# Strassen output sums shortened, and the second layer's query product moved ahead of its key/value product, with the transposes re-timed

A Trainium2 kernel in Tile, reviewed for correctness before it was run.

## The reference

~~~python
import math
import jax, jax.numpy as jnp
from jax import lax
import numpy as np
D_MODEL = 2048
BATCH = 1
SEQ = 512
DEPTH = 2
HEAD_DIM = 128
N_HEADS_A = D_MODEL // HEAD_DIM
N_KV_A = 4
ROT_DIM = HEAD_DIM // 4
IDX_HEADS = 16
IDX_DIM = 64
IDX_ROT = IDX_DIM // 4
TOPK_MAX = 256
N_HEADS_B = D_MODEL // HEAD_DIM
N_KV_B = 4
BLOCK_Q = 128
PLE_DIM = 256
ROPE_THETA = 500000.0
LN_EPS = 1e-5
N_A_LAYERS = DEPTH // 2
N_B_LAYERS = DEPTH - N_A_LAYERS
ALPHA = (2.0 * DEPTH) ** 0.25
BETA = (8.0 * DEPTH) ** -0.25
WIDTH_A = N_HEADS_A * HEAD_DIM
KVW_A = N_KV_A * HEAD_DIM
SPLITS_A = tuple(int(c) for c in np.cumsum([WIDTH_A, KVW_A, KVW_A, WIDTH_A, IDX_HEADS * IDX_DIM, IDX_DIM]))
COLS_A = WIDTH_A + 2 * KVW_A + WIDTH_A + IDX_HEADS * IDX_DIM + IDX_DIM + IDX_HEADS
WIDTH_B = N_HEADS_B * HEAD_DIM
KVW_B = N_KV_B * HEAD_DIM
kernel_name = "yoco_dsa_stickbreaking_deepnorm_ple"
def layer_norm(x, g, b):
    xf = x.astype(jnp.float32)
    mu = jnp.mean(xf, axis=-1, keepdims=True)
    var = jnp.mean(jnp.square(xf - mu), axis=-1, keepdims=True)
    y = (xf - mu) * lax.rsqrt(var + LN_EPS) * g.astype(jnp.float32) + b.astype(jnp.float32)
    return y.astype(x.dtype)
def partial_rope(x, positions, rot_dim):
    half = rot_dim // 2
    inv = 1.0 / (ROPE_THETA ** (jnp.arange(half, dtype=jnp.float32) / half))
    ang = positions.astype(jnp.float32)[..., None] * inv
    cos = jnp.cos(ang)[:, :, None, :]
    sin = jnp.sin(ang)[:, :, None, :]
    xr = x[..., :rot_dim].astype(jnp.float32)
    x1, x2 = xr[..., :half], xr[..., half:]
    rot = jnp.concatenate([x1 * cos - x2 * sin, x1 * sin + x2 * cos], axis=-1)
    return jnp.concatenate([rot.astype(x.dtype), x[..., rot_dim:]], axis=-1)
def to_blocks(a):
    b, s = a.shape[0], a.shape[1]
    return jnp.swapaxes(a.reshape((b, s // BLOCK_Q, BLOCK_Q) + a.shape[2:]), 0, 1)
def from_blocks(a):
    a = jnp.swapaxes(a, 0, 1)
    return a.reshape((a.shape[0], a.shape[1] * a.shape[2]) + a.shape[3:])
def mixer_a(x, w_in, w_o, positions):
    b, s, _ = x.shape
    proj = x @ w_in
    q, k, v, gate, iq, ik, iw = jnp.split(proj, SPLITS_A, axis=-1)
    q = partial_rope(q.reshape(b, s, N_HEADS_A, HEAD_DIM), positions, ROT_DIM)
    k = partial_rope(k.reshape(b, s, N_KV_A, HEAD_DIM), positions, ROT_DIM)
    v = v.reshape(b, s, N_KV_A, HEAD_DIM)
    iq = partial_rope(iq.reshape(b, s, IDX_HEADS, IDX_DIM), positions, IDX_ROT)
    ik = partial_rope(ik.reshape(b, s, 1, IDX_DIM), positions, IDX_ROT)[:, :, 0, :]
    n_sel = min(TOPK_MAX, s // 4)
    groups = N_HEADS_A // N_KV_A
    key_pos = jnp.arange(s, dtype=jnp.int32)
    idx_scale = (IDX_DIM ** -0.5) * (IDX_HEADS ** -0.5)
    starts = jnp.arange(s // BLOCK_Q, dtype=jnp.int32) * BLOCK_Q
    def block_fn(args):
        qb, iqb, iwb, start = args
        t = start + jnp.arange(BLOCK_Q, dtype=jnp.int32)
        dots = jnp.einsum('bqhd,bsd->bqhs', iqb, ik).astype(jnp.float32)
        iscore = jnp.einsum('bqhs,bqh->bqs', jax.nn.relu(dots), iwb.astype(jnp.float32)) * idx_scale
        causal = key_pos[None, :] <= t[:, None]
        iscore = jnp.where(causal[None], iscore, -jnp.inf)
        _, idx = lax.top_k(iscore, n_sel)
        ksel = jax.vmap(lambda kk, ii: kk[ii])(k, idx)
        vsel = jax.vmap(lambda vv, ii: vv[ii])(v, idx)
        qg = qb.reshape(b, BLOCK_Q, N_KV_A, groups, HEAD_DIM)
        logits = jnp.einsum('bqngd,bqknd->bqngk', qg, ksel).astype(jnp.float32) * (HEAD_DIM ** -0.5)
        valid = idx <= t[None, :, None]
        logits = jnp.where(valid[:, :, None, None, :], logits, -jnp.inf)
        wts = jax.nn.softmax(logits, axis=-1).astype(v.dtype)
        o = jnp.einsum('bqngk,bqknd->bqngd', wts, vsel)
        return o.reshape(b, BLOCK_Q, WIDTH_A)
    o = from_blocks(lax.map(block_fn, (to_blocks(q), to_blocks(iq), to_blocks(iw), starts)))
    return (o * jax.nn.silu(gate)) @ w_o
def shared_kv(x, w_kv):
    b, s, _ = x.shape
    k, v = jnp.split(x @ w_kv, [KVW_B], axis=-1)
    return k.reshape(b, s, N_KV_B, HEAD_DIM), v.reshape(b, s, N_KV_B, HEAD_DIM)
def mixer_b(x, w_in, w_o, k, v):
    b, s, _ = x.shape
    q, gate = jnp.split(x @ w_in, [WIDTH_B], axis=-1)
    q = q.reshape(b, s, N_HEADS_B, HEAD_DIM)
    groups = N_HEADS_B // N_KV_B
    key_pos = jnp.arange(s, dtype=jnp.int32)
    starts = jnp.arange(s // BLOCK_Q, dtype=jnp.int32) * BLOCK_Q
    def block_fn(args):
        qb, start = args
        t = start + jnp.arange(BLOCK_Q, dtype=jnp.int32)
        qg = qb.reshape(b, BLOCK_Q, N_KV_B, groups, HEAD_DIM)
        z = jnp.einsum('bqngd,bsnd->bngqs', qg, k).astype(jnp.float32) * (HEAD_DIM ** -0.5)
        strict = key_pos[None, :] < t[:, None]
        log_om = jnp.where(strict, -jax.nn.softplus(z), 0.0)
        suffix = lax.cumsum(log_om, axis=log_om.ndim - 1, reverse=True) - log_om
        a = jnp.where(strict, jnp.exp(jax.nn.log_sigmoid(z) + suffix), 0.0)
        o = jnp.einsum('bngqs,bsnd->bqngd', a.astype(v.dtype), v)
        return o.reshape(b, BLOCK_Q, WIDTH_B)
    o = from_blocks(lax.map(block_fn, (to_blocks(q), starts)))
    return (o * jax.nn.silu(gate)) @ w_o
def per_layer_embed(x, p_i, w_p, w_g):
    return (p_i @ w_p) * jax.nn.sigmoid(x @ w_g)
def setup_inputs(seed: int = 0) -> dict:
    key = jax.random.key(seed)
    ks = jax.random.split(key, 12)
    nrm = jax.random.normal
    x = nrm(ks[0], (BATCH, SEQ, D_MODEL), jnp.float32)
    p = nrm(ks[1], (DEPTH, BATCH, SEQ, PLE_DIM), jnp.float32)
    positions = jnp.broadcast_to(jnp.arange(SEQ, dtype=jnp.int32)[None, :], (BATCH, SEQ))
    w_in_a = nrm(ks[2], (N_A_LAYERS, D_MODEL, COLS_A), jnp.float32) * D_MODEL ** -0.5
    w_o_a = nrm(ks[3], (N_A_LAYERS, WIDTH_A, D_MODEL), jnp.float32) * (WIDTH_A ** -0.5 * BETA)
    w_kv_b = nrm(ks[4], (D_MODEL, 2 * KVW_B), jnp.float32) * D_MODEL ** -0.5
    w_in_b = nrm(ks[5], (N_B_LAYERS, D_MODEL, 2 * WIDTH_B), jnp.float32) * D_MODEL ** -0.5
    w_o_b = nrm(ks[6], (N_B_LAYERS, WIDTH_B, D_MODEL), jnp.float32) * (WIDTH_B ** -0.5 * BETA)
    ln_g = 1.0 + 0.02 * nrm(ks[7], (DEPTH, D_MODEL), jnp.float32)
    ln_b = 0.02 * nrm(ks[8], (DEPTH, D_MODEL), jnp.float32)
    w_ple = nrm(ks[9], (DEPTH, PLE_DIM, D_MODEL), jnp.float32) * PLE_DIM ** -0.5
    w_ple_gate = nrm(ks[10], (DEPTH, D_MODEL, D_MODEL), jnp.float32) * D_MODEL ** -0.5
    return {"x": x, "p": p, "positions": positions, "w_in_a": w_in_a, "w_o_a": w_o_a,
            "w_kv_b": w_kv_b, "w_in_b": w_in_b, "w_o_b": w_o_b, "ln_g": ln_g, "ln_b": ln_b,
            "w_ple": w_ple, "w_ple_gate": w_ple_gate}
def reference(x, p, positions, w_in_a, w_o_a, w_kv_b, w_in_b, w_o_b, ln_g, ln_b, w_ple, w_ple_gate):
    k_sh, v_sh = None, None
    for i in range(DEPTH):
        if i < N_A_LAYERS:
            h = mixer_a(x, w_in_a[i], w_o_a[i], positions)
        else:
            if i == N_A_LAYERS:
                k_sh, v_sh = shared_kv(x, w_kv_b)
            j = i - N_A_LAYERS
            h = mixer_b(x, w_in_b[j], w_o_b[j], k_sh, v_sh)
        x = layer_norm(ALPHA * x + h, ln_g[i], ln_b[i])
        x = x + per_layer_embed(x, p[i], w_ple[i], w_ple_gate[i])
    return x
_drawn_inputs = setup_inputs
def setup_inputs(seed=0):
    import zlib
    import numpy as np
    out = dict(_drawn_inputs(seed))
    spreads = {}
    factors = {}
    for name, (base, spread) in spreads.items():
        noise = np.random.default_rng([zlib.crc32(name.encode()), seed]).standard_normal(out[name].shape)
        drawn = base * np.exp(spread * noise) if base else spread * noise
        out[name] = __import__('jax').numpy.asarray(drawn.astype(out[name].dtype))
    for name, factor in factors.items():
        out[name] = (out[name] * factor).astype(out[name].dtype)
    return out
~~~

## The kernel before

This version passed the check below.

Parts that the change does not touch are left out, as marked.

~~~python
import math
from collections import deque
from contextlib import ExitStack
import concourse.bass as bass
import concourse.tile as tile
from concourse import mybir
from concourse._compat import with_exitstack
from concourse.masks import make_identity
F32 = mybir.dt.float32
F32R = mybir.dt.float32r
I32 = mybir.dt.int32
AF = mybir.ActivationFunctionType
ALU = mybir.AluOpType
PSUM = bass.MemoryType.PSUM
DRAM = bass.MemoryType.DRAM
T = 512
H = T // 2
D = 2048
NK = D // 128
NSEL = 128
ALPHA = 4.0 ** 0.25
HSCALE = 128.0 ** -0.5
FILL = -3.0e38
GONE = -3.4e38
MASK = -1.0e30
C_Q, C_K, C_V, C_G, C_IQ, C_IK = 0, 2048, 2560, 3072, 5120, 6144
# ... lines 27 to 31 left out
TWO_PI_PARTS = []
# ... lines 33 to 75 left out
):
# ... lines 77 to 101 left out
    top = ctx.enter_context(tc.tile_pool(name="top", bufs=1))
    ctx.enter_context(tc.tile_pool(name="edge", bufs=1, side="right")).tile([128, 24], F32, name="edge")
    dram = ctx.enter_context(tc.tile_pool(name="dram", bufs=1, space=DRAM))
    psum = ctx.enter_context(tc.tile_pool(name="psum", bufs=1, space=PSUM))
    ctx.enter_context(tc.manual_schedule(engines={nc.tensor.engine}))
    shift = [0]
    def bank(i, name="ps"):
        return psum.tile([128, 512], F32, name=name, tag=f"bank{(i + shift[0]) % 8}")
# ... lines 110 to 116 left out
    ident = top.tile([128, 128], F32, name="ident")
    make_identity(nc, ident)
    lnc = top.tile([128, 2, 2, NK], F32, name="lnc")
    neg = top.tile([128, 128], F32R, name="neg")
    tri = top.tile([128, 128], F32R, name="tri")
    XH = [top.tile([128, T], F32R, name=f"xh{k}") for k in range(NK)]
    XL = [top.tile([128, T], F32R, name=f"xl{k}") for k in range(NK)]
    F = [top.tile([128, 4, T], F32, name=f"f{c}") for c in range(4)]
# ... lines 125 to 149 left out
    def next_raw():
        while sent[0] < len(units) and len(raws) < (6 if homes and sent[0] in kv_units else 2 if sent[0] == 3 else 4 if 5 < sent[0] < 24 else 3):
# ... lines 152 to 156 left out
            else:
                raw = top.tile([128, 2, 512], F32, name="raw", tag="raw", bufs=3)
# ... lines 159 to 190 left out
    class Ahead:
        def __init__(self, items, n):
            self.items, self.n, self.waiting, self.rest = items, n, deque(), 0
        def prime(self):
            while len(self.waiting) < self.n:
# ... lines 196 to 200 left out
        def __next__(self):
            self.prime()
            if self.rest:
                self.rest -= 1
                return self.waiting.popleft()
            it = next(self.items, None)
            if it is not None:
                self.waiting.append(it)
            return self.waiting.popleft()
    class Fed:
        def __init__(self, ahead):
            self.items, self.waiting = ahead.items, ahead.waiting
            self.count = len(self.waiting)
        def push(self):
# ... lines 215 to 218 left out
        def __next__(self):
            return self.waiting.popleft()
    def weight_parts():
        return tuple(top.tile([128, 512], F32R, name=n, tag=n, bufs=3) for n in ("wh", "wl"))
# ... lines 223 to 303 left out
    PAIRED = [(c, k) for k in range(4) for c in (0, 1)] + [(c, k) for c in (0, 1) for k in range(4, 8)]
# ... lines 305 to 344 left out
    def one():
        paced(bg.popleft())
    def pumped_at(gen, when):
        for i, _ in enumerate(gen):
            if bg and i in when:
# ... lines 350 to 359 left out
    def strassen_items(widths, wp, places=None):
        units = [n for n in widths for _ in range(NK // 2)]
        made = [0]
        def prepare(n):
# ... lines 364 to 368 left out
            st = places[(made[0] - 1) // 8 * 2 + made[0] % 2] if places else wp.tile([128, 4 * H], F32, name="st", tag="st", bufs=2)
# ... lines 370 to 374 left out
        for u, n in enumerate(units, 1):
# ... lines 376 to 380 left out
            for j in range(rows):
                wh = top.tile([128, 512], F32R, name="wh", tag="wh", bufs=3)
                wl = top.tile([128, 512], F32R, name="wl", tag="wl", bufs=3)
                sh = wp.tile([128, 4, 128], F32R, name="sh", tag="sh", bufs=3)
                sl = wp.tile([128, 4, 128], F32R, name="sl", tag="sl", bufs=3)
# ... lines 386 to 393 left out
    def added_items(src, columns, places, wp, sent_ahead):
# ... lines 395 to 410 left out
        for u in range(n):
# ... lines 412 to 416 left out
            for j in range(2):
                wh = top.tile([128, 512], F32R, name="wh", tag="wh", bufs=3)
                wl = top.tile([128, 512], F32R, name="wl", tag="wl", bufs=3)
                sh = wp.tile([128, 4, 128], F32R, name="sh", tag="sh", bufs=3)
                sl = wp.tile([128, 4, 128], F32R, name="sl", tag="sl", bufs=3)
# ... lines 422 to 428 left out
    def kv_items(room, first, later, third=None):
# ... lines 430 to 434 left out
        def parts(src):
# ... lines 436 to 440 left out
            else:
                pair = [
                    room[1].tile([128, 4, 128], F32R, name=n, tag=n, bufs=3).rearrange("p a n -> p (a n)")
# ... lines 444 to 451 left out
        for _ in range(2 if third is None else 0):
            st = room[1].tile([128, 4 * H], F32, name="st", tag="st", bufs=2)
# ... lines 454 to 471 left out
        for k in range(8):
            three = ready
            for n, src in enumerate(three):
                if n == 2 and k < 7:
                    ready = sums()
                yield parts(src)
    def gemm_quarters(items, products):
        for k in range(NK // 2):
            for get, outs in products:
# ... lines 481 to 490 left out
    def gemm_s(items, C3, M):
        rows = M[0].shape[1]
        for k in range(NK // 2):
            b11, t1 = ((XH[k][:, s], XL[k][:, s]) for s in (slice(0, H), slice(H, T)))
            if C3[k][0].shape[1] == 4:
                t1 = tuple(part[:, 3] for part in C3[k])
            b21, b22 = ((XH[k + 8][:, s], XL[k + 8][:, s]) for s in (slice(0, H), slice(H, T)))
            t2, t3, t4 = ((C3[k][0][:, i], C3[k][1][:, i]) for i in range(3))
            for j in range(rows):
                pinned[0] = True
                a11, a22, a12, s1, s2, s3, s4 = next(items)
                pinned[0] = False
                terms = ((a11, b11), (a12, b21), (s2, t2), (s3, t3), (s1, t1), (s4, b22), (a22, t4))
                for i, (a, b) in enumerate(terms):
                    first, final = (j == 0, j == 1) if rows == 2 else (i % 2 == 0, i % 2 == 1 or i == 6)
                    mm3(M[i][:, j], a, b, k == 0 and first, k == NK // 2 - 1 and final)
                    yield
    def quarter(x, i, j0=0, rows=2):
        j = j0 + rows * (i % 2 == 0)
        t = H * (i in (1, 2))
        return x[:, j : j + rows, t : t + H]
    def combine_added(M, dst, u):
        m1, m2, m6, m7, m5, m3, m4 = M
        c11, c22, c12, c21 = (dst(i) for i in range(4))
        pinned[0] = True
        act.activation(u, m1, AF.Copy)
        act.activation(c21, m7, AF.Copy)
        act.activation(c22, m5, AF.Copy)
        dve.tensor_tensor(c11, m2, u, ALU.add)
        dve.tensor_tensor(u, m6, u, ALU.subtract)
        pinned[0] = False
        paced(dve.tensor_tensor, c12, m3, c22, ALU.subtract)
        return [
            lambda: dve.tensor_tensor(c22, c22, c21, ALU.subtract),
            lambda: dve.tensor_tensor(c21, c21, m4, ALU.add),
            lambda: dve.tensor_tensor(c12, c12, u, ALU.subtract),
            lambda: dve.tensor_tensor(c21, u, c21, ALU.subtract),
            lambda: dve.tensor_tensor(c22, c22, u, ALU.add),
        ]
    def combine(wp, M, dst, u=None):
        m1, m2, m6, m7, m5, m3, m4 = M
        if u is None:
            u = wp.tile([128, 2, H], F32, name="u", tag="u", bufs=1)
        u = u[:, : m1.shape[1]]
        c11, c22, c12, c21 = (dst(i) for i in range(4))
        pinned[0] = True
        act.activation(u, m1, AF.Copy)
        act.activation(c21, m7, AF.Copy)
        act.activation(c22, m5, AF.Copy)
        dve.tensor_tensor(c11, m2, u, ALU.add)
        dve.tensor_tensor(u, m6, u, ALU.add)
        pinned[0] = False
        def onto(c):
            dve.tensor_tensor(c, c, u, ALU.add)
        paced(dve.tensor_tensor, c12, m3, c22, ALU.add)
        return [
            lambda: dve.tensor_tensor(c22, c22, c21, ALU.add),
            lambda: dve.tensor_tensor(c21, c21, m4, ALU.subtract),
            *(lambda c=c: onto(c) for c in (c12, c21, c22)),
        ]
    def combine_onto(uv, M, x, z=None):
        m1, m2, m6, m7, m5, m3, m4 = M
        u, v, w = (uv[:, n : n + 2] for n in (0, 2, 4))
        z = u if z is None else z
        c11, c22, c12, c21 = (quarter(x, i) for i in range(4))
        pinned[0] = True
        act.activation(u, m1, AF.Copy)
        dve.scalar_tensor_tensor(c11, c11, ALPHA, m2, ALU.mult, ALU.add)
        act.activation(v, m7, AF.Copy)
        dve.tensor_tensor(w, m6, u, ALU.add)
        dve.tensor_tensor(c11, c11, u, ALU.add)
        act.activation(z, m5, AF.Copy)
        dve.scalar_tensor_tensor(c12, c12, ALPHA, m3, ALU.mult, ALU.add)
        dve.scalar_tensor_tensor(c21, c21, ALPHA, m4, ALU.mult, ALU.subtract)
        pinned[0] = False
        return [
            lambda: dve.tensor_tensor(v, v, w, ALU.add),
            lambda: dve.tensor_tensor(w, w, z, ALU.add),
            lambda: dve.tensor_tensor(c21, c21, v, ALU.add),
            lambda: dve.tensor_tensor(v, v, z, ALU.add),
            lambda: dve.tensor_tensor(c12, c12, w, ALU.add),
            lambda: dve.scalar_tensor_tensor(c22, c22, ALPHA, v, ALU.mult, ALU.add),
        ]
    def combine_last(wp, M, dst):
        m1, m2, m6, m7, m5, m3, m4 = M
        u = wp.tile([128, 2, H], F32, name="u", tag="u", bufs=1)
        c11, c22, c12, c21 = (dst(i) for i in range(4))
        pinned[0] = True
        act.activation(u, m1, AF.Copy)
# ... lines 580 to 607 left out
    def c3_tiles(wp, k):
        big = wp.tile([128, 6 * k, H], F32R, name=f"c{k}")
        spots.extend(big[:, 2 * n : 2 * n + 2].rearrange("p a t -> p (a t)") for n in range(3 * k))
        return [(big[:, n : n + 3], big[:, n + 3 : n + 6]) for n in range(0, 6 * k, 6)]
    PAIRS = [n for k in range(8) for n in (k, k + 8)]
# ... lines 613 to 634 left out
    PARTS = [512, 512, 512, 256, 256]
    LAST_PARTS = [512, 512, 512, 256, 128, 128]
    BLOCKS = (
# ... lines 638 to 644 left out
    SEVENS = (1, 2)
    def add_finish(layer, w_o):
# ... lines 647 to 649 left out
        for c in range(4):
            add_job(w_ple[layer], c * 512, nk=2)
        units.extend((w_ple_gate[layer], 2 * k, 2 * k + 1, BLOCKS[layer][c][0] * 128, 512) for c, k in PAIRED)
        if layer:
            for i in range(2, len(LAST_PARTS)):
                add_job(w_ple_gate[layer], sum(LAST_PARTS[:i]), LAST_PARTS[i], strassen=i < 5)
        else:
            for i in (2, 3, 4):
                add_job(w_ple_gate[layer], (BLOCKS[layer][i][0] * 128,), PARTS[i], strassen=i == 4)
    add_finish(0, w_o_a)
    kv_rows = w_kv_b.rearrange("(k p) (a n) -> k p a n", p=128, a=2)
    for n, k in enumerate((*range(8, NK), *range(8), *PAIRS)):
        kv_units[len(units)] = n
        units.append((kv_rows[k],))
    query_rows = w_in_b[:, :1024].rearrange("(k p) (a n) -> k p a n", p=128, a=2)
    for n, k in enumerate((*range(8, NK), *range(8), *PAIRS), 32):
        kv_units[len(units)] = n
        units.append((query_rows[k],))
    for g in (2, 3):
        add_job(w_in_b, g * 512, strassen=True)
    x2 = dram.tile([D, T], F32, name="x2")
    held = [dram.tile([128, 4, T], F32, name=f"held{i}") for i in range(2)]
    add_restored(w_in_b, D, x2)
    for g in range(1, 4):
        add_job(w_in_b, D + g * 512)
    add_finish(1, w_o_b)
    copies = []
# ... lines 677 to 683 left out
    def restored_items(between, by=dve, put=bg.extend):
        for k, n in ((0, 6), (4, 2)):
            yield from plain_items([(512, n)])
            raw = next_raw()
            put([lambda raw=raw, k=k: restore(raw, k, by) for k in range(k, k + 4)])
            if k:
                between()
        yield from plain_items([(512, 8)])
    def rope_tables(wk, Ct, St, inv, sgn, posf):
        ang = wk.tile([128, T], F32, name="ang", tag="ang", bufs=2)
        kk = wk.tile([128, T], F32, name="kk", tag="kk", bufs=2)
# ... lines 695 to 714 left out
    turned_keys = [dram.tile([128, 4, 128], F32, name=f"kd{g}") for g in range(4)]
    def by_token(x):
        return x.rearrange("p (t a i) -> p a t i", t=4, a=4)
    def by_place(x):
        return x.rearrange("p (a t i) -> p a t i", t=4, a=4)
    def turn_blocks(blocks, src):
        out = blocks.rearrange("p b (t i) -> p b t i", t=4)
        dve.transpose(out, src.rearrange("p t (b j) -> p b t j", b=4))
    def returned(held, blocks, rows):
        nc.sync.dma_start(held, blocks)
        for b in range(4):
# ... lines 726 to 733 left out
    ss = tc.tile_pool
    pa_ = ExitStack()
    pa = pa_.enter_context(ss(name="pa", bufs=1))
    am = [pa.tile([128, 128 * (i + 1)], F32, name=f"am{i}") for i in range(4)]
    pq_ = ExitStack()
    pq = pq_.enter_context(ss(name="pq", bufs=1))
    Cq = pq.tile([128, T], F32, name="Cq")
    Sq = pq.tile([128, T], F32, name="Sq")
    flat = [f.rearrange("p a (h t) -> p (a h) t", h=2) for f in F]
    SUMS = [tuple(f[:, k] for f in flat[1:]) for k in range(8)]
    T1 = [[f[:, k] for k in range(8)] for f in (flat[0], flat[3])]
    CA = []
    swapped = []
    held_t1 = dram.tile([128, 4, T], F32, name="heldt1")
    waiting = deque()
    held_g = {g: dram.tile([128, 4, T], F32, name=f"heldg{g}") for g in (1, 2)}
    held_q = [dram.tile([128, 4, T], F32, name=f"heldq{g}") for g in range(3)]
# ... lines 751 to 756 left out
    keys = ip.tile([128, 2, T], F32, name="ik")
    rls = ip.tile([128, 3, T], F32, name="rl")
    x_places.extend((keys, rls[:, 0:2]))
    Ci = ip.tile([128, T], F32, name="Ci")
    Si = ip.tile([128, T], F32, name="Si")
    B1 = ip.tile([128, T], F32R, name="B1")
    B2 = ip.tile([128, T], F32R, name="B2")
    iws = ip.tile([128, 4, 16], F32, name="iws")
    stacks = {}
    rc = ip.tile([128, 32], F32, name="rc")[:, :4]
    posi = Si.bitcast(I32)
    posf = ip.tile([128, T], F32, name="posf")
    LATE = T - NSEL
    late = slice(NSEL, T)
    def index_piece(c, j, rw):
        sa = ip.tile([128, LATE], F32R, name=f"sa{c}{j}")
        sb = ip.tile([128, LATE], F32R, name=f"sb{c}{j}")
        stacks[8 * c + 2 * j], stacks[8 * c + 2 * j + 1] = sa, sb
        def turn():
            sw = ip.tile([128, LATE], F32, name="isw", tag="isw", bufs=2)
# ... lines 777 to 786 left out
    def index_chunk(c, banks):
        for j in range(4):
            rw = ip.tile([128, LATE], F32, name="irw", tag="irw", bufs=6)
            act.activation(rw, banks[j], AF.Copy)
            index_piece(c, j, rw)
    def signs():
        trf = ip.tile([128, 128], F32, name="trf")
# ... lines 794 to 837 left out
    def topk(i):
        w = 128 * (i + 1)
        wk = pq.tile([128, T], F32, name="wk", tag="wk", bufs=1)[:, :w]
        m8 = pq.tile([128, 8], F32, name="m8", tag="m8", bufs=2)
        def first():
            dve.max(m8, am[i])
            dve.match_replace(wk, m8, am[i], GONE)
        def more():
            dve.max(m8, wk)
            dve.match_replace(wk, m8, wk, GONE)
# ... lines 848 to 873 left out
    def turned_rows(packed, back, view=lambda x: x, table=lambda x: x):
        sw = pq.tile([128, T], F32, name="sw", tag="sw", bufs=1)
# ... lines 876 to 886 left out
    def packed_rows():
        return pq.tile([128, T], F32, name="rp", tag="rp", bufs=1)
# ... lines 889 to 915 left out
    ca = pc_.enter_context(ss(name="ca", bufs=1, side="right")).tile([128, 48, H], F32R, name="ca")
    CA.extend([ca[:, 16 * i + 8 * part : 16 * i + 8 * part + 8] for part in range(2)] for i in range(3))
    sp = pc_.enter_context(ss(name="spa", bufs=1, side="right"))
    u, t3, t4 = (sp.tile([128, 2, T], F32, name=n) for n in ("u", "t3", "t4"))
# ... lines 920 to 927 left out
    def pair(first, name):
        return [bank((first + j) % 8, name) for j in range(2)]
    def half(row, t):
        return lambda k: (XH[k + row][:, t : t + H], XL[k + row][:, t : t + H])
    def summed(i):
        return lambda k: tuple(part[:, k] for part in CA[i])
    gemm = pumped(queries(2, (7, 0, 1, 2)), 3)
# ... lines 935 to 961 left out
    for j in range(2):
        paced(act.activation, c22[:, j], m7[j], AF.Copy)
    m6, m5, m3 = pair(3, "m6"), pair(5, "m5"), pair(7, "m3")
    gemm = gemm_quarters(kv, ((summed(0), m6), (half(0, H), m5), (half(8, H), m3)))
    for j in range(2):
        steps(gemm, 8)
        paced(act.activation, u[:, j], m1[j], AF.Copy)
        paced(dve.tensor_tensor, c11[:, j], c11[:, j], m1[j], ALU.add)
    steps(gemm, 42 - 16)
    def rest_items():
        yield from restored_items(lambda: None, act, lambda some: waiting.extendleft(reversed(some)))
        yield from plain_items([(512, NK)])
    two = [flat[0][:, 4 * n : 4 * n + 4].rearrange("p a t -> p (a t)") for n in range(2)]
    pinned[0] = True
    third, fourth = (t.rearrange("p a t -> p (a t)") for t in (t3, t4))
    places = [two[n % 2] for n in range(7)] + [(third, fourth, two[1], two[0])[n % 4] for n in range(14)] + [two[1], third, fourth]
    added = added_items(w_in_a, (C_G + 512, C_G + 1024, C_Q + 1536), places, sp, range(7, 21))
    items = Ahead(added, 2).prime()
    pinned[0] = False
    steps(gemm, 2)
    for j in range(2):
        paced(dve.tensor_tensor, u[:, j], u[:, j], m6[j], ALU.add)
    steps(gemm, 2)
    for j in range(2):
        paced(act.activation, c12[:, j], m5[j], AF.Copy)
    run(gemm)
    for j in range(2):
        paced(act.activation, t3[:, j], m3[j], AF.Copy)
    for out, more in ((c21, c22), (c22, c12), (c12, t3), (c12, u), (c21, u), (c22, u)):
        bg.append(lambda out=out, more=more: dve.tensor_tensor(out, out, more, ALU.add))
    homes.clear()
    KP = packed_rows()
    def key_rows(g, rows=slice(0, 128)):
        return Kf[rows, :, g * 128 : (g + 1) * 128]
    def key_turns(g):
        blocks = sp.tile([128, 4, 128], F32, name="kx", tag="kx", bufs=2)
        paced(turn_blocks, blocks, key_rows(g))
        yield
        yield from returned(
            turned_keys[g], blocks, lambda b: key_rows(g, slice(32 * b, 32 * b + 32)) if b else KP[32 * g : 32 * g + 32]
        )
    gated_sums = ca.rearrange("p (i s k) t -> p i s k t", i=3, s=2)
    C3A = [tuple(gated_sums[:, :, part, k] for part in range(2)) for k in range(8)]
    PUMPS = (
# ... lines 1006 to 1009 left out
    for n, g in enumerate((1, 2, 3)):
        M = product_banks(1 - n)
        gemm = pumped_at(gemm_s(items, C3A, M), PUMPS[n])
        if n == 1:
            bg.extend(rounds[2:])
            steps(gemm, 6)
            for k in range(4):
                turns = key_turns(k)
                for ahead in (5, 13, 2, 2, 2, 1):
                    next(turns, None)
                    steps(gemm, ahead)
        if n == 2:
            bg.extend(turned_rows(KP, lambda g: key_rows(g, slice(0, 32)), by_place, by_token))
        if n == 2:
            steps(gemm, 84)
# ... lines 1025 to 1027 left out
        if n < 2:
            bg.extend(combine_added(M, lambda i: quarter(F[3], i), u[:, :, 0:H]))
            bg.extend(lambda j=j: act.activation(F[3][:, j], F[3][:, j], AF.Silu) for j in range(4))
            bg.append(lambda g=g: nc.gpsimd.dma_start(held_g[g], F[3]))
    nc.gpsimd.dma_start(F[0][:, 2:4], held_q[0][:, 2:4])
    items = Ahead(rest_items(), 2).prime()
    spare_u = pq.tile([128, T], F32, name="wk", tag="wk", bufs=1).rearrange("p (j t) -> p j t", j=2)
    late = deque(combine_added(M, lambda i: quarter(F[3], i), spare_u))
    pc_.close()
    pkv_ = ExitStack()
    pkv = pkv_.enter_context(ss(name="pkv", bufs=1, side="right"))
    K = [tuple(pkv.tile([128, T], F32R, name=f"k{s}{g}") for s in "hl") for g in range(4)]
    V = [tuple(pkv.tile([128, 512], F32R, name=f"v{s}{t}") for s in "hl") for t in range(4)]
    shift[0] = 6
    def split_query(g, h):
        q = tuple(pkv.tile([128, T], F32R, name=f"q{s}", tag=f"q{s}", bufs=4) for s in "hl")
        split(*q, F[g][:, h])
        return q
    def split_value(t):
        split(*V[t], Vf[:, t])
    def split_key(g):
        split(*(by_token(k) for k in K[g]), key_rows(g).rearrange("p a (t i) -> p a t i", t=4))
    rows = packed_rows()
    turns = turned_rows(rows, lambda h: F[3][0:32, h])
    def pack_rows():
        for h in range(4):
            nc.gpsimd.dma_start(rows[32 * h : 32 * h + 32], F[3][0:32, h])
    Q = {}
    pb_ = ExitStack()
    pb = pb_.enter_context(ss(name="pb", bufs=1))
    P = {}
    def following_query(g, h):
        Q[g + 1, h] = split_query(g + 1, h)
    def scores(g, i):
        w = 128 * (i + 1)
        s = slice(i * 128, w)
        sm = pb.tile([128, 4, 4], F32, name="sm", tag="sm", bufs=2)
        P[i] = pb.tile([128, 4, 384 + 128 * (i % 2)], F32, name="p", tag=f"p{i % 2}")
        for h in range(4):
# ... lines 1067 to 1079 left out
            if (g, i, h) == (0, 3, 3):
                waiting.extend((*late, pack_rows, *[lambda: None] * 3, *turns))
            if (g, i, h) == (3, 3, 3):
                waiting.extend(lambda n=n: split(*plain(n), fblock(n)) for n in (0, 8, 1, 9))
# ... lines 1084 to 1086 left out
    class Apply:
# ... lines 1088 to 1090 left out
        def turn(self):
# ... lines 1092 to 1094 left out
            parts = tuple(pb.tile([128, 512], F32R, name=f"p{x}", tag=f"p{x}", bufs=2) for x in "hl")
# ... lines 1096 to 1113 left out
    def one_waiting():
        with tc.issue_after(newest["exp"].ins), tc.issue_after(newest["soft"].ins):
            waiting.popleft()()
    def weigh(g, h, sg):
        waiting.append(lambda: dve.tensor_tensor(F[g][:, h], F[g][:, h], sg, ALU.mult))
# ... lines 1119 to 1134 left out
    def beside(order, following, values):
        for c in order.replace(" ", ""):
# ... lines 1137 to 1140 left out
            elif c == "S":
                next(following)
            elif c == "T":
                values.turn()
            else:
                values.values()
    ORDERS = (
# ... lines 1148 to 1152 left out
    OTHERS = {
# ... lines 1154 to 1164 left out
    def first_query(h):
        Q[0, h] = split_query(0, h)
    for ahead, fn, n in (
        (1, lambda _: late.popleft()(), 0), (1, lambda _: late.popleft()(), 0), (1, split_key, 0),
        (2, first_query, 0), (2, first_query, 1), (2, split_value, 0), (1, split_value, 1), (1, first_query, 2),
        (1, split_key, 1), (1, first_query, 3),
    ):
        steps(fill, ahead)
        paced(fn, n)
    waiting.extend((
        *[lambda: None] * 2, lambda: split_key(2), lambda: split_key(3),
        lambda: nc.gpsimd.dma_start(F[1], held_q[1]), *[lambda: None] * 2, lambda: split_value(2), lambda: None,
        lambda: split_value(3), lambda: nc.gpsimd.dma_start(F[2], held_q[2]),
# ... lines 1178 to 1201 left out
    def finish_layer(layer, resid, last, keep, early, ahead):
# ... lines 1203 to 1205 left out
        op = op_.enter_context(tc.tile_pool(name=f"op{layer}", bufs=1))
        So, cen = (op.tile([128, T], F32, name=n) for n in ("So", "cen"))
        uv = op.tile([128, 6, H], F32, name="uv")
        os = os_.enter_context(tc.tile_pool(name=f"os{layer}", bufs=1))
        four = [os.tile([128, 8, H], F32R, name=f"c{k}") for k in range(8)]
        four = [(c[:, 0:4], c[:, 4:8]) for c in four]
        def parts_of(src):
            parts = tuple(lp.tile([128, T], F32R, name=n, tag=n, bufs=2) for n in ("th", "tl"))
# ... lines 1214 to 1222 left out
        def square(n):
# ... lines 1224 to 1226 left out
            sq = lp.tile([128, T], F32, name="sq", tag="sq", bufs=2)
# ... lines 1228 to 1234 left out
        def centred_residual(n):
            y = fblock(n)
            dve.scalar_tensor_tensor(y, y, ALPHA, cen, ALU.mult, ALU.subtract)
        def onto(n, b):
            dve.tensor_tensor(fblock(n), fblock(n), b, ALU.add)
        def first_onto(j, b):
# ... lines 1241 to 1296 left out
        for c in SEVENS:
            M = product_banks(3 - c)
# ... lines 1299 to 1323 left out
        E8 = [
            kept.enter_context(tc.tile_pool(name=f"e{i}{layer}", bufs=1, side="right")).tile([128, 4, T], F32, name=f"E{i}")
# ... lines 1326 to 1328 left out
        if layer:
            gp = fp_.enter_context(tc.tile_pool(name="gp", bufs=1, side="right"))
        np_ = ExitStack()
        fp = (np_ if layer else fp_).enter_context(tc.tile_pool(name=f"fp{layer}", bufs=1, side="right"))
        E = {n: e[:, j] for e, part in zip(E8, BLOCKS[layer]) for j, n in enumerate(part)}
        if not layer:
            E.update({n: fp.tile([128, T], F32, name=f"e{n}") for part in BLOCKS[layer][2:] for n in part})
        S = fp.tile([128, T], F32, name="S")
        rs = fp.tile([128, T], F32, name="rs")
        lp_ = ExitStack()
        lp = lp_.enter_context(tc.tile_pool(name=f"ln{layer}", bufs=1, side="right"))
        Qs = lp.tile([128, T], F32, name="Qs")
        if layer:
            staged = [lp.tile([128, 4, T], F32, name=f"E{i}") for i in (2, 3)]
            E.update({4 * i + j: e[:, j] for i, e in zip((2, 3), staged) for j in range(4)})
        praw = lp.tile([128, 2, T], F32, name="praw")
# ... lines 1345 to 1359 left out
        PT = [[lp.tile([128, T], F32R, name=f"pt{x}{a}") for x in "hl"] for a in range(2)]
# ... lines 1361 to 1407 left out
        def normalise(n):
# ... lines 1409 to 1416 left out
            dve.tensor_tensor(lo, y, hi.bitcast(F32), ALU.subtract)
        def store(n, k, t=slice(0, T), src=None):
            rows = last[n * 128 : (n + k) * 128, t].rearrange("(j p) t -> p j t", p=128)
            nc.sync.dma_start(rows, F[n // 4][:, n % 4 : n % 4 + k, t] if src is None else src)
        C = []
        def gate_sums():
            C.extend(c3_tiles(fp_.enter_context(tc.tile_pool(name="pg", bufs=1)), 8))
            tp = np_.enter_context(tc.tile_pool(name="tp", bufs=1, side="right"))
            for k in range(8):
                t = tp.tile([128, 4, H], F32, name="tf", tag="tf", bufs=2)
# ... lines 1427 to 1429 left out
        def last_gate(gitems, gemm, two):
            tc.keep_in_program_order(nc.scalar.preload_act_table_set("sigmoid_and_others"))
            def some():
                return gp.tile([128, T], F32, name="sg", tag="sg", bufs=4)
# ... lines 1434 to 1463 left out
            sw = np_.enter_context(tc.tile_pool(name="sw", bufs=1, side="right"))
# ... lines 1465 to 1473 left out
            M = product_banks(6)
# ... lines 1475 to 1481 left out
            M = [four[i // 2][:, i % 2 : i % 2 + 1] for i in range(7)]
# ... lines 1483 to 1541 left out
        with tc.tile_pool(name=f"pe{layer}", bufs=1, side="right") as ep:
            places = deque((S, rs))
            kv_room.append([[ep.tile([128, T], F32R, name=f"e{x}{n}") for x in "hl"] for n in range(2)])
# ... lines 1545 to 1580 left out
    def first_sums(E8):
        shared.extend(E8)
        for k in (4, 3):
            C3.extend(c3_tiles(pc_.enter_context(tc.tile_pool(name=f"pc{k}", bufs=1)), k))
# ... lines 1585 to 1614 left out
    C3.extend(c3_tiles(pc_.enter_context(tc.tile_pool(name="pc1", bufs=1)), 1))
    V, K = ([tuple(spots[n : n + 2]) for n in where] for where in ((0, 2, 4, 6), (8, 14) * 2))
    Q, A = ([tuple(spots[n : n + 2]) for n in where] for where in ((18, 12, 16, 10), (20, 22)))
# ... lines 1618 to 1631 left out
    with tc.tile_pool(name="sp", bufs=1) as sp:
        Kf, Vf = shared
        def pair(first, name):
            return [bank((first + j) % 8, name) for j in range(2)]
        def half(row, t):
            return lambda k: (XH[k + row][:, t : t + H], XL[k + row][:, t : t + H])
        def summed(i):
            return lambda k: (C3[k][0][:, i], C3[k][1][:, i])
        c11, c12, c21, c22 = Kf[:, 0:2], Kf[:, 2:4], Vf[:, 0:2], Vf[:, 2:4]
# ... lines 1641 to 1648 left out
        sp.tile([128, 2, H], F32, name="u", tag="u", bufs=1)
# ... lines 1650 to 1677 left out
        for j in range(2):
            paced(lambda: act.activation(c21[:, j], m4[j], AF.Copy, scale=-1.0))
        m1, m7 = pair(1, "m1"), pair(3, "m7")
        beside(
            gemm_quarters(items, ((half(0, 0), m1), (summed(1), m7))),
            {0: (lower(7, H),)},
        )
        for j in range(2):
            paced(act.activation, u[:, j], m1[j], AF.Copy)
            paced(dve.tensor_tensor, c11[:, j], c11[:, j], m1[j], ALU.add)
        for j in range(2):
            paced(act.activation, c22[:, j], m7[j], AF.Copy)
        m6, m5, m3 = pair(5, "m6"), pair(7, "m5"), pair(1, "m3")
        gemm = gemm_quarters(items, ((summed(0), m6), (half(0, H), m5), (half(8, H), m3)))
        def third_pass(gemm, following, u, t3, c12, m6, m5, m3):
            steps(gemm, 42)
            pinned[0] = True
# ... lines 1695 to 1697 left out
            for j in range(2):
                paced(dve.tensor_tensor, u[:, j], u[:, j], m6[j], ALU.add)
            steps(gemm, 2)
            for j in range(2):
                paced(act.activation, c12[:, j], m5[j], AF.Copy)
            run(gemm)
            for j in range(2):
                paced(act.activation, t3[:, j], m3[j], AF.Copy)
        def last_sums(u, t3, c12, c21, c22):
            for out, more in ((c21, c22), (c22, c12), (c12, t3), (c12, u), (c21, u), (c22, u)):
                bg.append(lambda out=out, more=more: dve.tensor_tensor(out, out, more, ALU.add))
        query_items = Ahead(kv_items([None, sp], [F[0][:, n] for n in (2, 3)], []), 4)
        homes[2] = F[3][:, 0:2]
        third_pass(gemm, query_items, u, t3, c12, m6, m5, m3)
        last_sums(u, t3, c12, c21, c22)
        items = query_items
        c11, c12, c21, c22 = F[0][:, 0:2], F[0][:, 2:4], F[1][:, 0:2], F[1][:, 2:4]
        t3 = F[2][:, 0:2]
        m2, m4 = pair(3, "m2"), pair(5, "m4")
        run(pumped_at(gemm_quarters(items, ((half(8, 0), m2), (summed(2), m4))), range(4, 32, 4)))
        drain()
        for j in range(2):
            paced(act.activation, c11[:, j], m2[j], AF.Copy)
        for j in range(2):
            paced(lambda: act.activation(c21[:, j], m4[j], AF.Copy, scale=-1.0))
        m1, m7 = pair(7, "m1"), pair(1, "m7")
        run(gemm_quarters(items, ((half(0, 0), m1), (summed(1), m7))))
        for j in range(2):
            paced(act.activation, u[:, j], m1[j], AF.Copy)
            paced(dve.tensor_tensor, c11[:, j], c11[:, j], m1[j], ALU.add)
        for j in range(2):
            paced(act.activation, c22[:, j], m7[j], AF.Copy)
        m6, m5, m3 = pair(3, "m6"), pair(5, "m5"), pair(7, "m3")
        gemm = gemm_quarters(items, ((summed(0), m6), (half(0, H), m5), (half(8, H), m3)))
        items = strassen_stream([512] * 2, sp)
        third_pass(gemm, items, u, t3, c12, m6, m5, m3)
        last_sums(u, t3, c12, c21, c22)
        turned_queries = [dram.tile([128, 4, 128], F32, name=f"qd{h}") for h in range(8)]
        def turns_of(held, n, place):
            blocks = F[3][:, n % 2].rearrange("p (b n) -> p b n", b=4)
            paced(turn_blocks, blocks, place(slice(0, 128)))
            yield
            yield from returned(held, blocks, lambda b: place(slice(32 * b, 32 * b + 32)))
        def key_place(g):
            return lambda rows: Kf[rows, :, g * 128 : (g + 1) * 128]
        def query_place(g, t):
            return lambda rows: F[g][rows, t].rearrange("p (a n) -> p a n", a=4)
        queries_of = [[(turned_queries[4 * g + t], t, query_place(g, t)) for t in range(4)] for g in range(2)]
        keys_of = [(turned_keys[g], g, key_place(g)) for g in range(4)]
        for n in (2, 3):
            dst = F[n]
            M = product_banks(3 - n)
            gemm = pumped_at(gemm_s(items, C3, M), (13, 20, 27, 34, 41, 53, 65, 77, 89, 101, 104, 107, 110))
            steps(gemm, 4)
            for unit in (*keys_of, *queries_of[0]) if n == 2 else queries_of[1]:
                turns = turns_of(*unit)
                for ahead in (4, 4, 1, 1, 1, 2):
                    next(turns, None)
                    steps(gemm, ahead)
            run(gemm)
            drain()
            if n == 3:
                items = Ahead(gate_items(), 2).prime()
                combined = combine_last(sp, M, lambda i: quarter(dst, i))
            else:
                bg.extend(combine(sp, M, lambda i: quarter(dst, i)))
                bg.extend(lambda t=t: split_values(t) for t in range(4))
                bg.append(lambda: split_keys(0))
# ... lines 1766 to 1768 left out
    def gate_first(banks):
        for kb in (*range(8, NK), *range(8)):
            wh, wl = next(items)
            for j, out in enumerate(banks):
                s = slice(j * 128, (j + 1) * 128)
                mm3(out, (wh[:, s], wl[:, s]), plain(kb), kb == 8, kb == 7)
                yield
    def work():
        return px.tile([128, 512], F32, name="wk", tag="wk", bufs=6)
    down = px.tile([128, 128], F32R, name="down")
    gone = [px.tile([128, 128], F32, name=f"gone{n}") for n in range(2)]
# ... lines 1780 to 1786 left out
    class Sticks:
# ... lines 1788 to 1821 left out
        def high(self, u):
# ... lines 1823 to 1831 left out
            hi = px.tile([128, 512], F32R, name="sh", tag="sh", bufs=2)
            dve.tensor_copy(hi, sp)
            if kb:
                rows = self.totals(kb)
                self.total[i, kb] = px.tile([128, 512], F32, name="t", tag="t", bufs=3)
                act.activation(self.total[i, kb][rows], z[rows], AF.Copy)
            self.state[u] = z, sp, hi
        def low(self, u):
            z, sp, hi = self.state[u]
            lo = px.tile([128, 512], F32R, name="sl", tag="sl", bufs=2)
# ... lines 1842 to 1920 left out
    def gate(n):
        steps(gemm, n)
        gated[0] += n
    def feed(most=9, ahead=10):
        while most and items.count < min(64, -(-(gated[0] + ahead) // 4)):
            strictly(items.push)
# ... lines 1927 to 1941 left out
    LOG_EXP = "natural_log_exp_and_others"
# ... lines 1943 to 1956 left out
    FIRST_TURNS = ((0, 0, 3), *[(1, 1, 3)] * 3, (2, 1, 3), *[(1, 1, 3)] * 2, (2, 1, 3), (1, 1, 3), (1, 1, 2), (1, 1, 3))
    TURNS = ((0, 0, 3), *[(1, 1, 3)] * 3, (2, 1, 3), *[(1, 1, 3)] * 3, (1, 1, 4), (1, 1, 2), (1, 1, 3))
# ... lines 1959 to 1989 left out
def kernel(x, p, positions, w_in_a, w_o_a, w_kv_b, w_in_b, w_o_b, ln_g, ln_b, w_ple, w_ple_gate):
    import numpy as np
    import concourse.bacc as _bacc
    from concourse.bass_utils import run_bass_kernel_spmd as _run
    def inverse_frequencies(half):
        j = np.arange(half, dtype=np.float32) / np.float32(half)
        return (np.float32(1.0) / (np.float32(500000.0) ** j)).astype(np.float32)
# ... lines 1997 to 2028 left out
    args = [
        nc.dram_tensor(n, a.shape, mybir.dt.from_np(a.dtype), kind="ExternalInput").ap() for n, a in ins.items()
    ]
    args.append(nc.dram_tensor("out_0_dram", (D, T), F32, kind="ExternalOutput").ap())
# ... lines 2033 to 2037 left out
~~~

## The change

The output sums of the seven-product multiplication are reordered so that one partial sum serves two quarters. This saves one VectorE pass in `combine`, `combine_added` and the two quarter-product sums. In the second layer the first 1024 query columns are now computed before keys and values, into the `shared` tiles. Their 32x32 block transposes and the stores to DRAM then run beside the key/value product instead of crowding the next one. Keys and values land in `F[0]` and `F[1]`; once keys are turned into `Kf` and values split, the turned queries return to the same places.

~~~diff
--- before.py
+++ after.py
@@ -520,13 +520,12 @@
         dve.tensor_tensor(u, m6, u, ALU.subtract)
         pinned[0] = False
         paced(dve.tensor_tensor, c12, m3, c22, ALU.subtract)
         return [
-            lambda: dve.tensor_tensor(c22, c22, c21, ALU.subtract),
-            lambda: dve.tensor_tensor(c21, c21, m4, ALU.add),
+            lambda: dve.tensor_tensor(c21, u, c21, ALU.subtract),
+            lambda: dve.tensor_tensor(c22, c22, c21, ALU.add),
+            lambda: dve.tensor_tensor(c21, c21, m4, ALU.subtract),
             lambda: dve.tensor_tensor(c12, c12, u, ALU.subtract),
-            lambda: dve.tensor_tensor(c21, u, c21, ALU.subtract),
-            lambda: dve.tensor_tensor(c22, c22, u, ALU.add),
         ]
     def combine(wp, M, dst, u=None):
         m1, m2, m6, m7, m5, m3, m4 = M
         if u is None:
@@ -539,15 +538,14 @@
         act.activation(c22, m5, AF.Copy)
         dve.tensor_tensor(c11, m2, u, ALU.add)
         dve.tensor_tensor(u, m6, u, ALU.add)
         pinned[0] = False
-        def onto(c):
-            dve.tensor_tensor(c, c, u, ALU.add)
         paced(dve.tensor_tensor, c12, m3, c22, ALU.add)
         return [
+            lambda: dve.tensor_tensor(c21, c21, u, ALU.add),
             lambda: dve.tensor_tensor(c22, c22, c21, ALU.add),
             lambda: dve.tensor_tensor(c21, c21, m4, ALU.subtract),
-            *(lambda c=c: onto(c) for c in (c12, c21, c22)),
+            lambda: dve.tensor_tensor(c12, c12, u, ALU.add),
         ]
     def combine_onto(uv, M, x, z=None):
         m1, m2, m6, m7, m5, m3, m4 = M
         u, v, w = (uv[:, n : n + 2] for n in (0, 2, 4))
@@ -656,16 +654,16 @@
         else:
             for i in (2, 3, 4):
                 add_job(w_ple_gate[layer], (BLOCKS[layer][i][0] * 128,), PARTS[i], strassen=i == 4)
     add_finish(0, w_o_a)
-    kv_rows = w_kv_b.rearrange("(k p) (a n) -> k p a n", p=128, a=2)
+    query_rows = w_in_b[:, :1024].rearrange("(k p) (a n) -> k p a n", p=128, a=2)
     for n, k in enumerate((*range(8, NK), *range(8), *PAIRS)):
         kv_units[len(units)] = n
-        units.append((kv_rows[k],))
-    query_rows = w_in_b[:, :1024].rearrange("(k p) (a n) -> k p a n", p=128, a=2)
+        units.append((query_rows[k],))
+    kv_rows = w_kv_b.rearrange("(k p) (a n) -> k p a n", p=128, a=2)
     for n, k in enumerate((*range(8, NK), *range(8), *PAIRS), 32):
         kv_units[len(units)] = n
-        units.append((query_rows[k],))
+        units.append((kv_rows[k],))
     for g in (2, 3):
         add_job(w_in_b, g * 512, strassen=True)
     x2 = dram.tile([D, T], F32, name="x2")
     held = [dram.tile([128, 4, T], F32, name=f"held{i}") for i in range(2)]
@@ -986,9 +984,9 @@
         paced(act.activation, c12[:, j], m5[j], AF.Copy)
     run(gemm)
     for j in range(2):
         paced(act.activation, t3[:, j], m3[j], AF.Copy)
-    for out, more in ((c21, c22), (c22, c12), (c12, t3), (c12, u), (c21, u), (c22, u)):
+    for out, more in ((c22, u), (c21, c22), (c22, c12), (c12, t3), (c12, u)):
         bg.append(lambda out=out, more=more: dve.tensor_tensor(out, out, more, ALU.add))
     homes.clear()
     KP = packed_rows()
     def key_rows(g, rows=slice(0, 128)):
@@ -1031,9 +1029,9 @@
             bg.append(lambda g=g: nc.gpsimd.dma_start(held_g[g], F[3]))
     nc.gpsimd.dma_start(F[0][:, 2:4], held_q[0][:, 2:4])
     items = Ahead(rest_items(), 2).prime()
     spare_u = pq.tile([128, T], F32, name="wk", tag="wk", bufs=1).rearrange("p (j t) -> p j t", j=2)
-    late = deque(combine_added(M, lambda i: quarter(F[3], i), spare_u))
+    late = deque((*combine_added(M, lambda i: quarter(F[3], i), spare_u), *[lambda: None] * 2))
     pc_.close()
     pkv_ = ExitStack()
     pkv = pkv_.enter_context(ss(name="pkv", bufs=1, side="right"))
     K = [tuple(pkv.tile([128, T], F32R, name=f"k{s}{g}") for s in "hl") for g in range(4)]
@@ -1164,9 +1162,9 @@
         OTHERS[g, 1] = "S T f S T S f V S f V ff"
     def first_query(h):
         Q[0, h] = split_query(0, h)
     for ahead, fn, n in (
-        (1, lambda _: late.popleft()(), 0), (1, lambda _: late.popleft()(), 0), (1, split_key, 0),
+        (1, lambda _: late.popleft()(), 0), (1, lambda _: late.popleft()(), 0), (0, lambda _: late.popleft()(), 0), (1, split_key, 0),
         (2, first_query, 0), (2, first_query, 1), (2, split_value, 0), (1, split_value, 1), (1, first_query, 2),
         (1, split_key, 1), (1, first_query, 3),
     ):
         steps(fill, ahead)
@@ -1703,26 +1701,42 @@
             run(gemm)
             for j in range(2):
                 paced(act.activation, t3[:, j], m3[j], AF.Copy)
         def last_sums(u, t3, c12, c21, c22):
-            for out, more in ((c21, c22), (c22, c12), (c12, t3), (c12, u), (c21, u), (c22, u)):
+            for out, more in ((c22, u), (c21, c22), (c22, c12), (c12, t3), (c12, u)):
                 bg.append(lambda out=out, more=more: dve.tensor_tensor(out, out, more, ALU.add))
-        query_items = Ahead(kv_items([None, sp], [F[0][:, n] for n in (2, 3)], []), 4)
+        kv = Ahead(kv_items([None, sp], [F[0][:, n] for n in (2, 3)], []), 4)
         homes[2] = F[3][:, 0:2]
-        third_pass(gemm, query_items, u, t3, c12, m6, m5, m3)
+        third_pass(gemm, kv, u, t3, c12, m6, m5, m3)
         last_sums(u, t3, c12, c21, c22)
-        items = query_items
+        items = kv
+        turned_queries = [dram.tile([4, 128, 4, 128], F32, name=f"qd{g}") for g in range(2)]
+        def query_turn(g, t):
+            blocks = sp.tile([128, 4, 128], F32, name="qx", tag="qx", bufs=2)
+            paced(turn_blocks, blocks, shared[g][:, t].rearrange("p (a n) -> p a n", a=4))
+            nc.sync.dma_start(turned_queries[g][t], blocks)
+        def query_back(g, b):
+            src = turned_queries[g].rearrange("t (a j) b n -> b j t a n", a=4)[b]
+            nc.sync.dma_start(F[g][32 * b : 32 * b + 32].rearrange("p t (a n) -> p t a n", a=4), src)
         c11, c12, c21, c22 = F[0][:, 0:2], F[0][:, 2:4], F[1][:, 0:2], F[1][:, 2:4]
         t3 = F[2][:, 0:2]
         m2, m4 = pair(3, "m2"), pair(5, "m4")
-        run(pumped_at(gemm_quarters(items, ((half(8, 0), m2), (summed(2), m4))), range(4, 32, 4)))
+        gemm = pumped_at(gemm_quarters(items, ((half(8, 0), m2), (summed(2), m4))), range(3, 27, 5))
+        for t in range(2):
+            steps(gemm, 10)
+            query_turn(0, t)
+        run(gemm)
         drain()
         for j in range(2):
             paced(act.activation, c11[:, j], m2[j], AF.Copy)
         for j in range(2):
             paced(lambda: act.activation(c21[:, j], m4[j], AF.Copy, scale=-1.0))
         m1, m7 = pair(7, "m1"), pair(1, "m7")
-        run(gemm_quarters(items, ((half(0, 0), m1), (summed(1), m7))))
+        gemm = gemm_quarters(items, ((half(0, 0), m1), (summed(1), m7)))
+        for g, t in ((0, 2), (0, 3), (1, 0), (1, 1), (1, 2), (1, 3)):
+            steps(gemm, 5)
+            query_turn(g, t)
+        run(gemm)
         for j in range(2):
             paced(act.activation, u[:, j], m1[j], AF.Copy)
             paced(dve.tensor_tensor, c11[:, j], c11[:, j], m1[j], ALU.add)
         for j in range(2):
@@ -1731,30 +1745,34 @@
         gemm = gemm_quarters(items, ((summed(0), m6), (half(0, H), m5), (half(8, H), m3)))
         items = strassen_stream([512] * 2, sp)
         third_pass(gemm, items, u, t3, c12, m6, m5, m3)
         last_sums(u, t3, c12, c21, c22)
-        turned_queries = [dram.tile([128, 4, 128], F32, name=f"qd{h}") for h in range(8)]
-        def turns_of(held, n, place):
-            blocks = F[3][:, n % 2].rearrange("p (b n) -> p b n", b=4)
-            paced(turn_blocks, blocks, place(slice(0, 128)))
+        def key_turns(g):
+            s = slice(g * 128, (g + 1) * 128)
+            blocks = F[3][:, g % 2].rearrange("p (b n) -> p b n", b=4)
+            paced(turn_blocks, blocks, F[0][:, :, s])
             yield
-            yield from returned(held, blocks, lambda b: place(slice(32 * b, 32 * b + 32)))
-        def key_place(g):
-            return lambda rows: Kf[rows, :, g * 128 : (g + 1) * 128]
-        def query_place(g, t):
-            return lambda rows: F[g][rows, t].rearrange("p (a n) -> p a n", a=4)
-        queries_of = [[(turned_queries[4 * g + t], t, query_place(g, t)) for t in range(4)] for g in range(2)]
-        keys_of = [(turned_keys[g], g, key_place(g)) for g in range(4)]
+            yield from returned(turned_keys[g], blocks, lambda b: Kf[32 * b : 32 * b + 32, :, s])
+        Vf = F[1]
         for n in (2, 3):
             dst = F[n]
             M = product_banks(3 - n)
             gemm = pumped_at(gemm_s(items, C3, M), (13, 20, 27, 34, 41, 53, 65, 77, 89, 101, 104, 107, 110))
-            steps(gemm, 4)
-            for unit in (*keys_of, *queries_of[0]) if n == 2 else queries_of[1]:
-                turns = turns_of(*unit)
-                for ahead in (4, 4, 1, 1, 1, 2):
-                    next(turns, None)
-                    steps(gemm, ahead)
+            if n == 2:
+                steps(gemm, 44)
+                for g in range(4):
+                    turns = key_turns(g)
+                    for ahead in (4, 9, 0, 0, 0, 2):
+                        next(turns, None)
+                        steps(gemm, ahead)
+                for b in range(4):
+                    query_back(0, b)
+                    steps(gemm, 1)
+            else:
+                steps(gemm, 104)
+                for b in range(4):
+                    query_back(1, b)
+                    steps(gemm, 1)
             run(gemm)
             drain()
             if n == 3:
                 items = Ahead(gate_items(), 2).prime()
~~~

## The check

The check is the build for the chip, then a run in the instruction-level simulator with its race detector on. The run must end, and the outputs must be finite and agree with the reference within bounds. The ways it can end:

A. it passes
B. a data race: two accesses to the same memory (SBUF, PSUM or DRAM) that nothing orders, a PSUM bank conflict among them
C. a semaphore race: a wait that different increments can meet, or an increment or clear that is not ordered with a wait and can change what the wait sees
D. deadlock or hang: instructions wait on each other for ever, whether the build finds the cycle, the simulator stops, or the run times out
E. NaN or inf turns up in an output or on the way
F. wrong values: finite, but they differ from the reference by more than the check allows
G. a read of memory that was never written or still holds another tile's data, or an access out of bounds
H. the build refuses the kernel: no space, an operand or instruction that the hardware rules do not allow, or a check of the builder such as low-precision accumulation
I. the chip stops the program with an error

## The review, before the run

**Algebra.**
- `combine_added` enters its list with u=m6-m1, c21=m7, c22=m5 and c12=m3-m5. The new list gives c21=u-m7, c22=m5+u-m7, c21=u-m7-m4 and c12-u, the same four results as before.
- `combine` gives c21=m7+u, then c22=m5+m7+u, then c21-m4, then c12+u. These also match.
- The new sum list `(c22, u), (c21, c22), (c22, c12), (c12, t3), (c12, u)` gives c22=m7+u, c21=-m4+m7+u, c22+m5 and c12=m5+m3+u. These match, and only rounding order differs.

**PSUM m4, now read one item later.** The visible `product_banks(1 - n)` and `product_banks(3 - n)` step down by one per pass, so the bank of m4 looks to be the one the next pass leaves alone. For the third pass, the extra `(0, lambda _: late.popleft()(), 0)` puts the m4 read after the same two `fill` steps as before. `late` holds 4+2 entries and three are popped, so three remain ahead of `pack_rows`, as before.

**Queries in `shared`.** `range(3, 27, 5)` gives five pumps for five sums in a 32-step product.
- `query_turn(0, 0)` and `query_turn(0, 1)` read c11, already final.
- The other six turns come after `drain()`, at 6 x 5 = 30 of 32 steps.
- `qx` has two slots. Each is freed by its DMA to `turned_queries[g][t]`, which Tile orders.

**Layout.** Turning leaves `[32q+i, b, 32a+j]` per token block. `query_back` writes `F[g][32b+i, t, 128q+32a+j]`, where the old per-block return put it if `returned` reads its blocks as `by_token` implies. All four token blocks are written before the read, so no DRAM byte is unwritten. The source's t and a dims merge (65536 = 4 x 16384), so the DMA needs three dims.

**F[0]: keys out, queries in.** In pass n=2 the five sums pop at 13, 20, 27, 34 and 41. `steps(gemm, 44)` precedes the first `key_turns`. Four keys at 15 steps reach 104, and `query_back(0, b)` ends at 108 of 112. Every transpose reading `F[0]` is therefore traced before the overwrite. Each key generator still gets six `next` calls.

**F[1]: values out, queries in.** In pass n=3 the visible `bg` entries are four combine items, four `split_values` and one `split_keys`, popped at 13 to 34, 41 to 77, and 89. `query_back(1, b)` starts after 104 steps, so the values are read first. `V` and `K[0]` alias `C3[0]` to `C3[3]`, last used at steps 13, 27, 41 and 55. The earlier pops still follow those uses.

**Weight streams.** Both row views are `[k, p, 2, 512]`, and `kv_units` keeps its 0 to 63 numbering. Columns 0 to 511 go to `shared[0]`/`F[0]` and the rest to `shared[1]`/`F[1]`, consistent with heads 0-3/4-7 and K/V.

**Space.** `qx` adds 4 KiB. The visible tiles of this phase then come to about 217 KB per partition. The first layer's gate phase visibly needs about 218 KB, and it was accepted.

**Ordering.** New dependencies all run forward in program order, and PE order is unchanged, so no slot cycle appears.

**Least trusted.** `Vf = F[1]` depends on hidden code: `split_values` must read `Vf`, and nothing later may use `Vf` as scratch, because `F[1]` then holds queries. Next come hidden callers of `combine` that might count its list. Last is the first layer's `t3`, now read on the fourth pop and also reused as a place for weight sums. All visible uses agree.

Chances: A 79%, B 2%, C 1%, D 3%, E 1%, F 6%, G 2%, H 5%, I 1%.

Forecast: A.

## The result

The version passed the check.

## An earlier try

An earlier version of this change deadlocked:

~~~text
DeadlockException: Deadlock detected!
Tile o_4841 (needed by I-4891, InstMatmult from kernel.py::114) is waiting for a slot of tag 'bank5' of pool 'psum' (bufs=1); all of that tag's slots are held by m6_4135.
Tile raw_4915 (needed by I-4916, InstDMACopy from kernel.py::185) is waiting for a slot of tag 'raw' (without tag= or offset=, a tile's tag is its name) of pool 'top' (bufs=3); all of that tag's slots are held by raw_4818, raw_4820, raw_4913.
Tile wh_4917 (needed by I-4919, InstActivation from kernel.py::93) is waiting for a slot of tag 'wh' (without tag= or offset=, a tile's tag is its name) of pool 'top' (bufs=3); all of that tag's slots are held by wh_4762, wh_4822, wh_4882.
If the tiles on a line above must be live at the same time, raise bufs= for their tag or give some of them another tag.
  line 2051, in kernel: with tile.TileContext(nc, schedule_with_timeline_sim=True) as tc:
~~~

From that version to this one:

~~~diff
--- before.py
+++ after.py
@@ -1024,19 +1024,19 @@
         run(gemm)
         drain()
         if n < 2:
             bg.extend(combine_added(M, lambda i: quarter(F[3], i), u[:, :, 0:H]))
             bg.extend(lambda j=j: act.activation(F[3][:, j], F[3][:, j], AF.Silu) for j in range(4))
             bg.append(lambda g=g: nc.gpsimd.dma_start(held_g[g], F[3]))
     nc.gpsimd.dma_start(F[0][:, 2:4], held_q[0][:, 2:4])
     items = Ahead(rest_items(), 2).prime()
     spare_u = pq.tile([128, T], F32, name="wk", tag="wk", bufs=1).rearrange("p (j t) -> p j t", j=2)
-    late = deque(combine_added(M, lambda i: quarter(F[3], i), spare_u))
+    late = deque((*combine_added(M, lambda i: quarter(F[3], i), spare_u), *[lambda: None] * 2))
     pc_.close()
     pkv_ = ExitStack()
     pkv = pkv_.enter_context(ss(name="pkv", bufs=1, side="right"))
     K = [tuple(pkv.tile([128, T], F32R, name=f"k{s}{g}") for s in "hl") for g in range(4)]
     V = [tuple(pkv.tile([128, 512], F32R, name=f"v{s}{t}") for s in "hl") for t in range(4)]
     shift[0] = 6
     def split_query(g, h):
         q = tuple(pkv.tile([128, T], F32R, name=f"q{s}", tag=f"q{s}", bufs=4) for s in "hl")
         split(*q, F[g][:, h])
@@ -1157,19 +1157,19 @@
         (3, 2): "S T f S T f V S T f V S f V fffff",
         (3, 3): "T ff T f V T f V T f V f V",
     }
     for g in (2, 3):
         OTHERS[g, 0] = "S T S f S f V S fff"
         OTHERS[g, 1] = "S T f S T S f V S f V ff"
     def first_query(h):
         Q[0, h] = split_query(0, h)
     for ahead, fn, n in (
-        (1, lambda _: late.popleft()(), 0), (1, lambda _: late.popleft()(), 0), (1, split_key, 0),
+        (1, lambda _: late.popleft()(), 0), (1, lambda _: late.popleft()(), 0), (0, lambda _: late.popleft()(), 0), (1, split_key, 0),
         (2, first_query, 0), (2, first_query, 1), (2, split_value, 0), (1, split_value, 1), (1, first_query, 2),
         (1, split_key, 1), (1, first_query, 3),
     ):
         steps(fill, ahead)
         paced(fn, n)
     waiting.extend((
         *[lambda: None] * 2, lambda: split_key(2), lambda: split_key(3),
         lambda: nc.gpsimd.dma_start(F[1], held_q[1]), *[lambda: None] * 2, lambda: split_value(2), lambda: None,
         lambda: split_value(3), lambda: nc.gpsimd.dma_start(F[2], held_q[2]),
~~~

## Which parts matter

Each of these was run through the same check:

- the change without its part at lines 524 to 528 (from `lambda: dve.tensor_tensor(c22, c22, c21, ALU.subtract),`) of the kernel before: passed the check
- the change without its part at lines 543 to 667 (from `def onto(c):`) of the kernel before: gave wrong values ("output 0 (1, 512, 2048): relative error 2.066e-01 (under 2e-2 is asked for); farthest at (0, 90, 528): 2.827533721923828 for 1.52841055393219")

## Why

**The bank of m4 in the last gate pass.** This is where an earlier try of the change deadlocked. The new `combine_added` list reads `m4` in its third entry, `dve.tensor_tensor(c21, c21, m4, ALU.subtract)`; the old list read it in its second. No other entry of either list reads PSUM.

For the third pass the list is kept in `late`. In the earlier try `late` had four entries and the fill loop popped two, so the `m4` read was left over. Its next place in code order is `waiting.extend((*late, pack_rows, ...` at `(0, 3, 3)`.

The third pass calls `product_banks(-1)` with `shift` still 0. If its seven tiles take consecutive banks, the seventh is in bank (-1+6) mod 8 = 5. That fits the holder `m6_4135` in `bank5`, if names count from zero. The body of `product_banks` is not printed.

In code order the holder comes first, then the waiter `o_4841`. In the earlier try the read that frees the bank came only with the entries queued at `(0, 3, 3)`. TensorE is under `tc.manual_schedule`, so a blocked matmul blocks all later ones. Entries drawn through `one_waiting` carry `issue_after` edges to recent attention instructions, which likely depend on those later matmuls. That last link is inferred, since the lines are left out.

The fix is `(0, lambda _: late.popleft()(), 0)`. It traces the `m4` read after the same two `fill` steps as in the version before. The two empty lambdas make six entries; after three pops three remain ahead of `pack_rows`, as before. The fix was run only as a whole, so the padding alone is not run.

**The sums.** With u=m6-m1, the new `combine_added` list gives c21=u-m7-m4 and c22=m5+u-m7, as the old one did. The run with the old list restored at lines 524 to 528 also passed, so the two lists are interchangeable within the bounds. That run leaves four entries in `late`, and the extra pop does no harm.

**Weight order against consumers.** The stream now sends `query_rows` first, and `query_turn` reads `shared[g]` while `key_turns` reads `F[0]`. Both row views have one shape, so no build check separates them. With lines 543 to 667 restored, the stream sends keys and values first while the later code still expects queries. That run gave a relative error of 2.066e-01. The part also restores the old `combine` list, but that list gives the same sums, so the stream order is the likely cause.

**Keys, values and queries sharing F[0] and F[1].** `gemm_s` yields 8 x 2 x 7 = 112 steps. In pass n=2 the five sums pop at 13 to 41, before `steps(gemm, 44)` ends. Four key turns of 15 steps reach 104, and only then does `query_back(0, b)` write `F[0]`. In pass n=3 the visible value splits pop at 41 to 77, before `query_back(1, b)` writes `F[1]` after step 104. Tile orders each overwrite behind reads traced earlier. A `query_back` moved ahead of those reads would give queries in place of keys or values, without a race. Such a slip is not run.

**Not settled.** `Vf = F[1]` must reach `split_values`, which is left out; the pass fits that but shows no more. Other callers of `combine` and later uses of `Vf` are also not printed.

## On a chip

No run on a chip is shown, so the f32r numerics and the hand-placed `steps` counts are proven only in the simulator. From the code, `query_back` keeps partitions in dim 0 and moves runs of 128 floats, 512 bytes. The Trainium skill's page "DMA: Bandwidth & Descriptors" asks for partitions in dim 0 and gives 512 bytes as the smallest transfer for line rate, so nothing visible there points to misaddressing.

## The review in hindsight

The forecast was right. The deciding step was "the extra `(0, lambda _: late.popleft()(), 0)` puts the m4 read after the same two `fill` steps as before". The review also counted three entries left ahead of `pack_rows`. The earlier try lacked both the extra pop and the padding and deadlocked on `bank5`; the two were not run apart, but the mechanism above points to the pop.

The step-by-step count for `F[0]` and `F[1]` and the check that both row views have one shape also stand.

One gap is the ranking. "Least trusted" named `Vf = F[1]`, callers of `combine` and `t3`, but not `late`. The `m4` read also moved from second to third in `combine` and in the first two gate passes, but `late` is the place where the earlier try was shown to hold a PSUM bank too long. "New dependencies all run forward in program order" does not by itself exclude a slot deadlock. The question to ask here is whether the read that frees a bank can issue before the matmul that needs the bank; the "PSUM m4" paragraph showed that the read is traced after the same `fill` steps as before, and the Ordering paragraph did not use it.

## What to carry to other kernels

When a list of deferred operations is reordered, find the entry that reads PSUM and recount the pops made before the next matmul that needs that bank. In the earlier try, one place later put such a read behind the last early pop, and the kernel, whose TensorE order is fixed, deadlocked. When two weight streams of one shape are swapped, change the stream and every consumer together, because here a mismatch showed up only in the comparison with the reference. Where a buffer takes over a new role, count in steps that every read of the old contents is traced before the first overwrite.
